# A change to a kernel

A Trainium2 kernel in Tile. Each change is traced through the code before it is run; then its result is given, and at the end why.

## The inputs

From the reference program:

~~~python
D_MODEL = 1024
BATCH = 1
SEQ = 512
DEPTH = 2
N_MIXERS = 2
RMS_EPS = 1e-6
GM_CHUNK = 128
GM_WIDTH = 2 * D_MODEL
GM_GROUPS = 8
GM_GROUP_DIM = GM_WIDTH // GM_GROUPS
RET_QK_DIM = 256
RET_HEADS = D_MODEL // RET_QK_DIM
RET_V_DIM = 2 * D_MODEL // RET_HEADS
RET_CHUNK = 128
ROPE_BASE = 10000.0
D_FF = 4 * D_MODEL
N_A = (DEPTH + 1) // 2
N_B = DEPTH // 2
kernel_name = "hybrid_gmlp_retention_trunk"
_drawn_inputs = setup_inputs
def setup_inputs(seed: int = 0) -> dict:
    key = jax.random.key(seed)
    ks = jax.random.split(key, 16)
    f32 = jnp.float32
    nrm = lambda k, shape, scale: jax.random.normal(k, shape, f32) * scale
    return {
        "x": nrm(ks[0], (BATCH, SEQ, D_MODEL), 1.0),
        "norm_mix_g": 1.0 + nrm(ks[1], (DEPTH, D_MODEL), 0.02),
        "norm_ffn_g": 1.0 + nrm(ks[2], (DEPTH, D_MODEL), 0.02),
        "a_w_in": nrm(ks[3], (N_A, D_MODEL, 2 * GM_WIDTH), D_MODEL ** -0.5),
        "a_b_in": nrm(ks[4], (N_A, 2 * GM_WIDTH), 0.02),
        "a_v_norm_g": 1.0 + nrm(ks[5], (N_A, GM_WIDTH), 0.02),
        "a_w_s": nrm(ks[6], (N_A, GM_GROUPS, GM_CHUNK, GM_CHUNK), GM_CHUNK ** -0.5),
        "a_b_s": 1.0 + nrm(ks[7], (N_A, GM_GROUPS, GM_CHUNK), 0.02),
        "a_w_out": nrm(ks[8], (N_A, GM_WIDTH, D_MODEL), GM_WIDTH ** -0.5),
        "b_w_in": nrm(ks[9], (N_B, D_MODEL, 2 * RET_HEADS * (RET_QK_DIM + RET_V_DIM)), D_MODEL ** -0.5),
        "b_head_norm_g": 1.0 + nrm(ks[10], (N_B, RET_HEADS * RET_V_DIM), 0.02),
        "b_w_out": nrm(ks[11], (N_B, RET_HEADS * RET_V_DIM, D_MODEL), (RET_HEADS * RET_V_DIM) ** -0.5),
        "mlp_w1": nrm(ks[12], (DEPTH, D_MODEL, D_FF), D_MODEL ** -0.5),
        "mlp_w2": nrm(ks[13], (DEPTH, D_FF, D_MODEL), D_FF ** -0.5),
        "final_norm_g": 1.0 + nrm(ks[14], (D_MODEL,), 0.02),
    }
def setup_inputs(seed=0):
    import zlib
    import numpy as np
    out = dict(_drawn_inputs(seed))
    spreads = {}
    factors = {'a_b_in': 2.947,
     'a_v_norm_g': 16.573,
     'a_b_s': 18.127,
     'b_head_norm_g': 147.601,
     'final_norm_g': 23.462,
     'norm_ffn_g': 4.578}
    for name, (base, spread) in spreads.items():
        noise = np.random.default_rng([zlib.crc32(name.encode()), seed]).standard_normal(out[name].shape)
        drawn = base * np.exp(spread * noise) if base else spread * noise
        out[name] = __import__('jax').numpy.asarray(drawn.astype(out[name].dtype))
    for name, factor in factors.items():
        out[name] = (out[name] * factor).astype(out[name].dtype)
    return out
~~~

## The kernel

This version passes the check below. Parts that the changes do not touch are left out, as marked.

~~~python
from contextlib import ExitStack
import numpy as np
import concourse.bass as bass
import concourse.tile as tile
from concourse import mybir
from concourse.masks import make_identity
from concourse._compat import with_exitstack
F32 = mybir.dt.float32
F32R = mybir.dt.float32r
I32 = mybir.dt.int32
AF = mybir.ActivationFunctionType
ALU = mybir.AluOpType
PSUM = bass.MemoryType.PSUM
P = 128
T = 512
D = 1024
KD = D // P
NT = T // P
FF = 4096
GW = 2048
H = 4
DK = 256
DV = 512
EPS = 1e-6
class Raw:
    def __init__(self, src, parts=1, adds=(), over=None):
        self.src, self.parts, self.tile, self.done = src, parts, None, 0
        self.adds, self.over, self.next, self.slot, self.split, self.uses = adds, over, None, None, 0, 0
        self.extra = True
        self.after = 0
        if over is not None:
            over.next = self
    def free(self):
        return self.split >= self.uses and (self.next is None or self.next.free())
class Piece:
    def __init__(self, raw, view, shape, raws=(), make=None, over=None):
        self.raws, self.view, self.shape = [raw, *raws], view, shape
        self.make, self.over = make, over
        self.src = self.hi = self.lo = None
def pieces_f(w, rows, cols):
    out = []
    for c in range(cols[0], cols[1], 256):
        raw = Raw(w[rows[0] : rows[1], c : c + 256].rearrange("(k p) n -> p k n", p=P))
        for i in range(2):
            out.append(Piece(raw, (slice(None), slice(None), slice(i * P, (i + 1) * P)), [P, 8, P]))
    return out
def pieces_t(w, rows, cols, parts=1):
    out = []
    for r in range(rows[0], rows[1], 512):
        raw = Raw(w[r : r + 512, cols[0] : cols[1]].rearrange("(k p) n -> p k n", p=P), parts)
        for i in range(2):
            out.append(Piece(raw, (slice(None), slice(2 * i, 2 * i + 2), slice(None)), [P, 2, 512]))
    return out
def pieces_o(w, rows, cols):
    out = []
    for c in range(cols[0], cols[1], 512):
        raw = Raw(w[rows[0] : rows[1], c : c + 512].rearrange("(k p) n -> p k n", p=P))
        for i in range(2):
            out.append(Piece(raw, (slice(None), slice(None), slice(i * 256, (i + 1) * 256)), [P, 4, 256]))
    return out
@with_exitstack
def trunk(ctx, tc, x, norm_mix_g, norm_ffn_g, a_w_in, a_b_in, a_v_norm_g, a_w_s, a_b_s, a_w_out,
# ... lines 63 to 65 left out
    keep = ctx.enter_context(tc.tile_pool(name="keep", bufs=1))
    wts = ctx.enter_context(tc.tile_pool(name="wts", bufs=3))
    bigp = ctx.enter_context(tc.tile_pool(name="bigp", bufs=17))
    work = ctx.enter_context(tc.tile_pool(name="work", bufs=2))
    psum = ctx.enter_context(tc.tile_pool(name="psum", bufs=6, space=PSUM))
    LOOK = 3
    extra = []
    def big(shape, dt, name):
        return bigp.tile(shape, dt, tag="big", name=name)
    def tmp(name, tag, bufs=2):
        return work.tile([P, T], F32, tag=tag, name=name, bufs=bufs)
    def zt(name):
        return tmp(name, "z", 4)
    def acc(name):
        return psum.tile([P, 512], F32, tag="acc", name=name, bufs=6)
    def mis(name):
        return psum.tile([P, 512], F32, tag="mis", name=name, bufs=2)
    def f32(ap):
        return ap.bitcast(F32)
    ident = keep.tile([P, P], F32, name="ident")
    onesr = keep.tile([P, P], F32R, name="onesr")
    rows = keep.tile([P, P], F32, name="rows")
    rows2 = keep.tile([16, P], F32, name="rows2")
    gT = keep.tile([P, 80], F32, name="gT")
    wide = keep.tile([P, D], F32, name="wide")
    rbc, r2bc = wide[:, 0:T], wide[:, T:D]
    r4 = keep.tile([P, NT], F32, name="r4")
    ssqv = keep.tile([P, NT, 4], F32, name="ssqv")
    rs4 = keep.tile([P, NT], F32, name="rs4")
    ssf = keep.tile([P, NT, 2], F32, name="ssf")
    ms0 = keep.tile([P, NT], F32, name="ms0")
    mhalf = keep.tile([P, 2 * NT], F32, name="mhalf")
    two = keep.tile([P, 64], F32, name="two")
    mone = keep.tile([P, NT], F32, name="mone")
    r2s = keep.tile([P, 2, NT], F32, name="r2s")
    ssh = keep.tile([P, H, NT], F32, name="ssh")
    msh = keep.tile([P, H, NT], F32, name="msh")
    rh = keep.tile([P, H, NT], F32, name="rh")
    keep.tile([P, 216], F32, name="fill")
# ... lines 105 to 122 left out
    MIX, FFN, VG, HG, BU = 0, 16, 32, 48, 64
# ... lines 124 to 126 left out
    def load_part(r):
        s = r.src.shape[1] // r.parts
        i = r.done
        nc.sync.dma_start(out=r.tile[:, i * s : (i + 1) * s, :], in_=r.src[:, i * s : (i + 1) * s, :])
        r.done += 1
    def place(r):
# ... lines 133 to 136 left out
        if used.count("own") < 2:
            r.slot = "own"
            return wts.tile(shape, F32, tag="raw", name=name, bufs=2)
# ... lines 140 to 165 left out
    def add_up(r):
        for src in r.adds:
            nc.gpsimd.dma_start(out=r.tile, in_=src, accum_op=ALU.add)
    def release():
        nonlocal hold
        held, hold = hold, None
        for r in held:
            add_up(r)
    def prep_tiles(i):
        p = order[i]
        p.hi = wts.tile(p.shape, F32R, tag="wH", name=f"wH{i}", bufs=4)
        p.lo = wts.tile(p.shape, F32R, tag="wL", name=f"wL{i}", bufs=3)
# ... lines 178 to 192 left out
    def lower(low):
        while pos["low"] < min(low, len(order)):
            p = order[pos["low"]]
            nc.vector.tensor_sub(out=p.lo, in0=p.src, in1=f32(p.hi))
            for r in p.raws:
                r.split += 1
            pos["low"] += 1
            load_raws()
    def launch(g):
        if next(g, "end") != "end":
            pending.append(g)
    def advance():
        for g in list(pending):
            if next(g, "end") == "end":
                pending.remove(g)
    def flush():
        while pending:
            advance()
    def refill():
        n = pos["done"]
        prep(n + (LOOK if n >= 4 else 1), n + (LOOK - 1 if n >= 4 else 1))
    def step(fn, *ps):
        for p in ps:
            order.append(p)
            for r in p.raws:
                if r not in raws:
                    r.extra = may["extra"]
                    raws.append(r)
            for r in p.raws:
                r.uses += 1
        steps.append((fn, ps))
    def do(fn):
        step(lambda: fn())
    def mm3(ps, ah, al, bh, bl, start, stop, resumed=False):
        for i, (a, b) in enumerate(((ah, bh), (ah, bl), (al, bh))):
            nc.tensor.matmul(ps, lhsT=a, rhs=b, start=start and i == 0, stop=stop and i == 2, skip_group_check=resumed)
    state = {}
    def norm_chunk(k, gcol):
        norm_split(k, gcol)
        squares(k, gcol)
    def fresh_h(k):
        if k % 4 == 0:
            for h, n in ((hH, "hH"), (hL, "hL")):
                t = big([P, 4, T], F32R, f"{n}{k}")
                h[k : k + 4] = [t[:, i, :] for i in range(4)]
    def norm_split(k, gcol):
        fresh_h(k)
        g = gT[:, gcol + k : gcol + k + 1]
        nc.vector.tensor_scalar_mul(hH[k], xT[k], g)
        nc.vector.scalar_tensor_tensor(out=hL[k], in0=xT[k], scalar=g, in1=f32(hH[k]), op0=ALU.mult, op1=ALU.subtract)
    def squares(k, gcol):
        if k == 0:
            state["ssq"] = tmp(f"ssq{gcol}", "ssq", 1)
            nc.scalar.activation(state["ssq"], xT[k], AF.Square)
        else:
            sq = tmp(f"sq{gcol}_{k}", "sq")
            nc.scalar.activation(sq, xT[k], AF.Square)
            nc.gpsimd.tensor_tensor(out=state["ssq"], in0=state["ssq"], in1=sq, op=ALU.add)
    def rsqrt(dst, a, n):
        nc.gpsimd.tensor_tensor(out=dst, in0=a, in1=mhalf[:, 0:n], op=ALU.pow)
    def over_tokens(v):
        return v.unsqueeze(2).broadcast_to([P, NT, P])
    def by_token(v):
        return v.rearrange("p (n j) -> p n j", j=P)
    diag_mask = ident.unsqueeze(1).broadcast_to([P, NT, P])
    def split(src, name, low=nc.vector):
        tag = "uz" if src.shape[1] == T else "small"
        hi, lo = [work.tile(list(src.shape), F32R, tag=tag, name=f"{name}_{i}", bufs=2) for i in range(2)]
        nc.scalar.copy(out=hi, in_=src)
        low.tensor_tensor(out=lo, in0=src, in1=f32(hi), op=ALU.subtract)
        return hi, lo
    def stats(ssq, dst, scale, name, power=mhalf):
        hi, lo = split(ssq, f"st_{name}", nc.gpsimd)
        yield
        ps = mis(f"st_{name}")
        nc.tensor.matmul(ps, lhsT=onesr, rhs=hi, start=True, stop=False)
        nc.tensor.matmul(ps, lhsT=onesr, rhs=lo, start=False, stop=True)
        own = tmp(f"own_{name}", "uz")
        a = work.tile([P, NT], F32, tag="ms", name=f"ms_{name}", bufs=2)
# ... lines 272 to 276 left out
    def by_half(v):
        return v.rearrange("p (n j) -> p n j", j=64)
    def wide_stats(ssq, dst, scale, name):
        hi, lo = split(ssq, f"st_{name}", nc.gpsimd)
        yield
        ps = mis(f"st_{name}")
        nc.tensor.matmul(ps, lhsT=onesr, rhs=hi, start=True, stop=False)
        nc.tensor.matmul(ps, lhsT=onesr, rhs=lo, start=False, stop=True)
        own = tmp(f"own_{name}", "uz")
        a, r = [work.tile([P, 8], F32, tag=t, name=f"{t}_{name}", bufs=1) for t in ("wa", "wr")]
# ... lines 287 to 292 left out
        part = work.tile([P, 8], F32R, tag="wp", name=f"wp_{name}", bufs=1)
        nc.scalar.copy(out=part, in_=r)
        nc.vector.tensor_sub(out=part[64:P, :], in0=r[64:P, :], in1=f32(part[64:P, :]))
        dg = work.tile([P, T], F32R, tag="uz", name=f"dg_{name}", bufs=2)
        nc.vector.tensor_tensor(out=by_half(dg), in0=mask, in1=f32(part).unsqueeze(2).broadcast_to([P, 8, 64]), op=ALU.mult)
        yield
        ps = mis(f"bc_{name}")
        nc.tensor.matmul(ps, lhsT=onesr, rhs=dg, start=True, stop=True)
        nc.scalar.copy(out=dst, in_=ps)
    def spread(src, dst, name):
        d = []
        for part in split(src, f"sp_{name}"):
            dg = work.tile([P, T], F32R, tag="uz", name=f"dg{len(d)}_{name}", bufs=2)
            nc.vector.tensor_tensor(out=by_token(dg), in0=diag_mask, in1=over_tokens(f32(part)), op=ALU.mult)
            d.append(dg)
        yield
        ps = mis(f"bc_{name}")
        nc.tensor.matmul(ps, lhsT=onesr, rhs=d[0], start=True, stop=False)
        nc.tensor.matmul(ps, lhsT=onesr, rhs=d[1], start=False, stop=True)
        nc.scalar.copy(out=dst, in_=ps)
    def norm(name, by_token=False):
        if by_token:
            yield from stats(state["ssq"], r4, 1.0 / D, name)
            yield from spread(r4, rbc, name)
        else:
            yield from wide_stats(state["ssq"], rbc, 1.0 / D, name)
    def norm_squares(name):
        yield from stats(state["ssq"], r2s[:, 0, :], 1.0 / D, name, mone)
        nc.vector.tensor_scalar(out=r2s[:, 1, :], in0=r2s[:, 0, :], scalar1=-1.0, scalar2=0.0, op0=ALU.mult, op1=ALU.add)
    def mm_f(p, ps, bH, bL, ks, last):
        for k in ks:
            mm3(ps, p.hi[:, k, :], p.lo[:, k, :], bH[k], bL[k], k == 0, k == last)
    def mm_o(p, t, ps, bH, bL):
        ts = slice(t * P, (t + 1) * P)
        for k in range(4):
            mm3(ps, p.hi[:, k, ts], p.lo[:, k, ts], bH[:, k, :], bL[:, k, :], k == 0, k == 3)
    def feat(p, bufs, evac, name, behind=None, bank=acc, first=False):
        def run(p):
            ps = bank(name)
            mm_f(p, ps, *bufs(), range(8), 7)
            advance()
            refill()
            if first:
                launch(evac(ps))
            if behind:
                behind()
            if not first:
                launch(evac(ps))
        step(run, p)
    def feat_late(p, q, bufs, evacs, name, cut, behind=None):
        def run(p, q):
            pa, pb = acc(f"{name}a"), acc(f"{name}b")
            flush()
            for ks in (range(cut), range(cut, 8)):
                for r, ps in ((p, pa), (q, pb)):
                    mm_f(r, ps, *bufs(), ks, 7)
            advance()
            refill()
            if behind:
                behind()
            launch(evacs[0](pa))
            launch(evacs[1](pb))
        step(run, p, q)
    def tokens(plist, bufs, evac, name, behind=None, last=None, banks=(acc,) * 4):
# ... lines 357 to 381 left out
    def hs():
        return hH, hL
    fresh = set()
    def seven(w, row, col, a, dst, name, plan=range(7), behind={}, after={}, last=None, apart=False, scaled=False, swap=False):
        def part(i, j):
            r, c = row + 512 * i, col + 512 * (1 - j if swap else j)
            return w[r : r + 512, c : c + 512].rearrange("(k p) n -> p k n", p=P)
# ... lines 389 to 394 left out
        BANK = "acbacda" if apart else "acbacaa"
        FIRST = (0, 1, 2, 5) if apart else (0, 1, 2)
        OUT = [[((0, 0), ALU.add)], [((1, 1), ALU.add)], [((0, 0), ALU.add)], [((0, 1), ALU.subtract)], [((0, 1), ALU.add)],
# ... lines 398 to 401 left out
        def add_to(m, n, t, op, bank):
            m, n = 2 * m + t, 1 - n if swap else n
            v, sign = dst[n][:, m, :], op == ALU.subtract
            if (n, m // 2) in fresh:
                nc.scalar.activation(v, bank, AF.Copy, scale=-1.0 if sign else 1.0)
            elif scaled:
                nc.vector.scalar_tensor_tensor(out=v, in0=bank, scalar=r2s[:, int(sign), m : m + 1], in1=v, op0=ALU.mult, op1=ALU.add)
            else:
                nc.vector.tensor_tensor(out=v, in0=v, in1=bank, op=op)
# ... lines 411 to 434 left out
        def ending(p, q):
            (m, n), op = OUT[plan[-1]][0]
            for t in range(2):
                bk = banks[BANK[plan[-1]]][t]
                for kk in range(4):
                    r = (p, q)[kk // 2]
                    mm3(bk, *parts[plan[-1]](kk, t), r.hi[:, kk % 2, :], r.lo[:, kk % 2, :], False, kk == 3, True)
                add_to(m, n, t, op, bk)
                last(t)
        def form(s):
            if s not in parts:
                parts[s] = a(s)
# ... lines 447 to 451 left out
    def half(v):
        return v.rearrange("p (k t) -> p k t", t=T // 2)
    def side_split(sp):
        return lambda k, t: tuple(sp[:, j, k, t * P : (t + 1) * P] for j in range(2))
    def side_acts(b, name):
        sums = {}
        def block(h, ts, c):
            return aF[b + h][:, 2 * c : 2 * c + 2, ts]
# ... lines 460 to 474 left out
        def make(s):
            sp = big([P, 2, 4, T // 2], F32R, f"sp{name}{s}")
            vs = []
            for c in range(2):
                vs.append(src(s, c))
                nc.scalar.copy(out=sp[:, 0, 2 * c : 2 * c + 2, :], in_=vs[c])
            for c in range(2):
                hi, lo = (sp[:, j, 2 * c : 2 * c + 2, :] for j in range(2))
                nc.vector.tensor_sub(out=lo, in0=vs[c], in1=f32(hi))
            return side_split(sp)
# ... lines 485 to 487 left out
        def g(k):
            return gT[:, gcol + k : gcol + k + 1]
        def scaled(c, k0, ts):
            t = half(sums["all"][:, 2 + c, :])
            for i in range(2):
                k = k0 + 2 * c + i
                nc.scalar.activation(t[:, i, :], xT[k][:, ts], AF.Copy, scale=g(k))
            return t
        def combine(out, c, k0, ts, t):
            for i in range(2):
                k = k0 + 2 * c + i
                nc.vector.scalar_tensor_tensor(out=out[:, i, :], in0=xT[k][:, ts], scalar=g(k), in1=t[:, i, :], op0=ALU.mult, op1=ALU.subtract)
# ... lines 500 to 533 left out
    def load_x(b, h=None):
        s = slice(0, 256) if h is None else slice(h * P, (h + 1) * P)
        nc.sync.dma_start(out=xr2[b // 2][:, b % 2, :, s], in_=xb[:, :, b * 256 + s.start : b * 256 + s.stop])
    def load_bias(j, t):
        bx[j] = t
        nc.sync.dma_start(out=t, in_=a_b_in[0, GW + 512 * j : GW + 512 * (j + 1)].partition_broadcast(P))
    def load_a():
        load_bias(0, r2bc)
        bx["ws"] = big([P, 2, 8, P], F32, "ws")
        nc.sync.dma_start(out=bx["ws"][:, 0], in_=a_w_s[0].rearrange("g t s -> t g s"))
    def columns(src, lo, hi):
        n = hi - lo
        ps = mis(f"g_t{lo}")
        nc.tensor.transpose(ps[:, 0:n], src[0:n, :], ident[0:n, 0:n])
        nc.vector.tensor_copy(gT[:, lo:hi], ps[:, 0:n])
    def x_chunk(k, first=None):
        ps = (mis, acc)[k // 2 % 2](f"xt{k}")
        for n in range(NT):
            nc.tensor.transpose(ps[:, n * P : (n + 1) * P], xr2[k // 4][:, k // 2 % 2, n, (k % 2) * P : (k % 2 + 1) * P], ident)
# ... lines 553 to 563 left out
    def ws_prep():
        w = bx["ws"]
        for i in range(2):
            ps = mis(f"wst{i}")
            for g in range(4):
                nc.tensor.transpose(ps[:, g * P : (g + 1) * P], w[:, 0, 4 * i + g, :], ident)
            nc.scalar.copy(out=w[:, 1, 4 * i : 4 * i + 4, :], in_=ps.rearrange("p (g t) -> p g t", t=P))
        nc.gpsimd.affine_select(out=w[:, 1], in_=w[:, 1], pattern=[[0, 8], [1, P]], compare_op=ALU.is_ge, fill=0.0, base=0, channel_multiplier=-1)
        bsh = bx["bs"] = w[:, 0]
        nc.sync.dma_start(out=bsh, in_=a_b_s[0].partition_broadcast(P))
    def evac_v(j):
        def ev(n, ps):
            if n == 0:
                v_raw[j] = big([P, NT, 512], F32, f"v{j}")
            z, v = zt(f"vz{j}_{n}"), v_raw[j][:, n, :]
            nc.vector.scalar_tensor_tensor(out=z, in0=ps, scalar=r4[:, n : n + 1], in1=bx[j], op0=ALU.mult, op1=ALU.add)
            nc.scalar.activation(v, z, AF.Gelu_apprx_tanh)
            for _ in range(2 + n if j == 0 else 0):
                yield
            nc.scalar.activation(z, v, AF.Square, accum_out=ssqv[:, n, j : j + 1])
        return ev
    def evac_part(j, ns):
        for n in ns:
            z, v = zt(f"vz{j}_{n}"), v_raw[j][:, n, :]
            nc.vector.scalar_tensor_tensor(out=v, in0=v, scalar=r4[:, n : n + 1], in1=bx[j], op0=ALU.mult, op1=ALU.add)
            nc.scalar.activation(v, v, AF.Gelu_apprx_tanh)
            nc.scalar.activation(z, v, AF.Square, accum_out=ssqv[:, n, j : j + 1])
    def v_stats():
        s = work.tile([P, NT], F32, tag="ms", name="ssv", bufs=2)
        a = work.tile([P, NT], F32, tag="ms2", name="msv", bufs=1)
        nc.vector.tensor_reduce(out=s, in_=ssqv, op=ALU.add, axis=mybir.AxisListType.X)
        nc.vector.tensor_scalar(out=a, in0=s, scalar1=1.0 / GW, scalar2=EPS, op0=ALU.mult, op1=ALU.add)
        rsqrt(rs4, a, NT)
        v_scale(0)
    def v_scale(j):
        for n in range(NT):
            v = v_raw[j][:, n, :]
            nc.scalar.activation(v, v, AF.Copy, scale=rs4[:, n : n + 1])
    def evac_u(f):
        def ev(ps):
            j, c = f // 4, f % 4
            if c == 0:
                gu[j] = big([P, 4, T], F32, f"gu{j}")
            while "rbc" not in state:
                yield
            z = zt(f"uz{f}")
            nc.vector.tensor_mul(z, ps, rbc)
            nc.scalar.activation(gu[j][:, c, :], z, AF.Gelu_apprx_tanh, bias=gT[:, BU + f : BU + f + 1])
        return ev
    def gate(f):
        j, c, g = f // 4, f % 4, f // 2
        ps = mis(f"sg{f}")
        for n in range(NT):
            nc.tensor.matmul(ps[:, n * P : (n + 1) * P], lhsT=v_raw[j][:, n, c * P : (c + 1) * P], rhs=bx["ws"][:, 1, g, :], start=True, stop=True)
# ... lines 618 to 636 left out
    def evac_x(gcol=None, scaled=False):
        def ev(i, ps):
            if scaled:
                t = tmp(f"xs{i}", "uz")
                nc.vector.tensor_mul(t, ps, r2bc)
                nc.vector.tensor_add(xT[i], xT[i], t)
            else:
                nc.vector.tensor_add(xT[i], xT[i], ps)
            if gcol is not None:
                norm_chunk(i, gcol)
        return ev
    def out_piece(p, i, h, name, gcol=None, between=None, behind=None, act=None, bank=acc, scaled=False):
        ev = evac_x(gcol, scaled)
        hi, lo = act or (yH, yL)
        def run(p):
            for t in range(2):
                ps = bank(f"{name}{h}_{i}{t}")
                mm_o(p, t, ps, hi[h], lo[h])
                if t == 1:
                    advance()
                    refill()
                    if behind:
                        behind()
                elif between:
                    between()
                ev(2 * i + t, ps)
        step(run, p)
    def nxt(g, times=1):
        return lambda: [next(g, None) for _ in range(times)]
    nrm = norm("mix0", True)
    vl = [pieces_t(win, (0, D), (GW + 512 * j, GW + 512 * (j + 1)), parts=4 if j == 0 else 1) for j in range(4)]
    accs0 = {}
    def two_chunks(i):
        prep(i + 2)
        for k in (2 * i + 2, 2 * i + 3):
            x_chunk(k)
        for k in (2 * i, 2 * i + 1):
            squares(k, MIX)
    def first_chunk(k):
        p = order[0]
        x_chunk(k, [lambda: nc.scalar.copy(out=p.hi[:, k, :], in_=p.raws[0].tile[:, k, :]),
                    lambda: nc.vector.tensor_sub(out=p.lo[:, k, :], in0=p.raws[0].tile[:, k, :], in1=f32(p.hi[:, k, :]))])
# ... lines 679 to 717 left out
    def U(j, i, f=None, behind=None, bank=acc):
        feat(ul[j][i], hs, evac_u(4 * j + i), f"u{j}_{i}", (lambda: gate(f)) if f is not None else behind, bank)
    def O(j, i, f=None):
        out_piece(ol[j][i], i, j, "o", FFN if j == 3 else None, behind=(lambda: gate(f)) if f is not None else None)
    def load_ahead():
        extra.extend(big([P, 2048], F32, f"morew{i}") for i in range(2))
        load_raws()
    def begin_v01():
        fresh.update((n, m) for n in range(2) for m in range(2))
        for j in (1, 2):
            vq[j - 1] = v_raw[j] = big([P, NT, 512], F32, f"v{j}")
    def rbc_ready():
        next(nrm, None)
        state["rbc"] = True
    def side_ahead():
        for j in (1, 2):
            load_bias(j, tmp(f"bv{j}", "uz"))
        form_w(1)
# ... lines 736 to 743 left out
    for what in "puupupuupupupup":
# ... lines 745 to 749 left out
        else:
            U(i // 4, i % 4, behind={0: rbc_ready, 1: side_ahead, 5: lambda: load_bias(3, r2bc)}.get(i), bank=mis if i in (0, 2) else acc)
            i += 1
    tokens(vl[3], hs, evac_v(3), "v3", {0: lambda: evac_part(1, (2, 3)), 1: ws_prep})
# ... lines 754 to 780 left out
    def evac_n(l, q, i):
        def ev(ps):
            b = 2 * q + i // 4
            if i % 4 == 0:
                aF[b] = big([P, 4, T], F32, f"aF{l}{q}_{i}")
            a = aF[b][:, i % 4, :]
            if l == 1:
                nc.scalar.activation(a, ps, AF.Relu)
                nc.scalar.activation(a, a, AF.Square)
                return iter(())
            return evac_0(ps, a, i)
        return ev
# ... lines 793 to 805 left out
    def split_a(l, i):
        b = 6 + i // 4
        if i % 4 == 0:
            aH[b] = big([P, 4, T], F32R, f"aH{l}_{i}")
            aL[b] = big([P, 4, T], F32R, f"aL{l}_{i}")
        h, lo, a = aH[b][:, i % 4, :], aL[b][:, i % 4, :], aF[b][:, i % 4, :]
        nc.scalar.copy(out=h, in_=a)
        nc.vector.tensor_sub(out=lo, in0=a, in1=f32(h))
    def last_acts():
        return tuple([d[j][:, c, :] for j in (6, 7) for c in range(4)] for d in (aH, aL))
    def dense(l, hooks):
# ... lines 817 to 821 left out
        for q in range(3 if l == 0 else 2):
# ... lines 823 to 826 left out
            for what in "upupupupuupuupp" if q == 2 else "upupupupupupupu":
# ... lines 828 to 830 left out
                    if q == 2 and j in (6, 7):
                        do(lambda js={6: (2, 3), 7: range(4, 8)}[j]: [split_a(l, i) for i in js])
                else:
                    feat(pl[i], hs, evac_n(l, q + 1, i), f"up{l}{q + 1}_{i}", bank=mis)
                    i += 1
                    if q == 2 and i == 8:
                        do(lambda: [split_a(l, i) for i in range(2)])
        if l == 0:
            do(lambda: extra.clear())
    def got_rbc(l, g):
        next(g, None)
        state["rbc", l] = True
    nrm_f0 = norm("ffn0")
    def tok0():
        for c in range(2):
            tok[c] = big([P, NT, 512], F32, f"ytok{c}")
        fresh.update((n, m) for n in range(2) for m in range(2))
    def down_last(gcol, ahead):
        pl = pieces_f(mlp_w2[0], (3072, 4096), (0, D))
        ev = evac_x(gcol)
        def back(i):
            ps = mis(f"yt{i}")
            for n in range(NT):
                nc.tensor.transpose(ps[:, n * P : (n + 1) * P], tok[i // 4][:, n, (i % 4) * P : (i % 4 + 1) * P], ident)
            nc.vector.tensor_add(xT[i], xT[i], ps)
        def evac(i):
            return lambda ps: (ev(i, ps), iter(()))[1]
        feat_late(pl[0], pl[1], last_acts, (evac(0), evac(1)), "dn0", 4, lambda: (back(0), back(1)))
        for i in range(2, 8):
            feat(pl[i], last_acts, evac(i), f"dn0_{i}", lambda i=i: back(i))
            if i in ahead:
                ahead[i]()
    do(tok0)
    dense(0, {2: nxt(nrm_f0), 3: nxt(nrm_f0), 4: nxt(nrm_f0), 5: lambda: got_rbc(0, nrm_f0)})
    do(flush)
    bw = b_w_in[0]
    QW, KW, VW, GWT = 0, H * DK, 2 * H * DK, 2 * H * DK + H * DV
    POFF = [0, 512, 896, 1152]
    tab, qk, vv, pp = {}, {}, {}, {}
    class Lazy(dict):
        def __init__(self, name):
            self.name = name
        def __missing__(self, n):
            self[n] = big([P, NT, DV], F32, f"{self.name}{n}")
            return self[n]
    vF, gF = [Lazy("vF0"), Lazy("vF2")], [Lazy("gF0"), Lazy("gF2")]
    def kept(make):
        made = {}
        def a(s):
            if s not in made:
                made[s] = make(s)
            return made[s]
        return a
    def side_f(name):
        hF = {}
        sums = side_acts(8, name)
        def whole(b):
            aF[8 + b] = hF[b] = big([P, 4, T], F32, f"hF{b}")
            for i in range(4):
                nc.vector.tensor_add(out=hF[b][:, i, :], in0=f32(hH[4 * b + i]), in1=f32(hL[4 * b + i]))
        def make(s):
            if s in (0, 2, 6):
                k0, t0 = {0: (0, 0), 2: (4, 0), 6: (4, 2)}[s]
                return lambda k, t: tuple(v[k0 + k][:, (t0 + t) * P : (t0 + t + 1) * P] for v in (hH, hL))
            return sums(s)
        return whole, make
    def twofold(c, dst, side, name, plan, hooks, swap=False):
        return seven(bw, 0, c, side, dst, name, plan, hooks, swap=swap)
    PLAN_G = (1, 4, 0, 3, 5, 2, 6)
    hooksV, hooksG = [{}, {}], [{}, {}]
    whole, make_f = side_f("x")
    sides = [kept(side_h(MIX + 8, "v")), kept(make_f)]
    tV, form_v, prodV = zip(*[twofold(VW + 1024 * i, vF[i], sides[i], "vw"[i], range(7), hooksV[i]) for i in range(2)])
    tG, form_g, prodG = zip(*[twofold(GWT + 1024 * i, gF[i], sides[i], "gj"[i], PLAN_G, hooksG[i], True) for i in range(2)])
    down_last(MIX + 8, {4: lambda: raws.append(tV[0])})
    nrm1 = norm("mix1", True)
    def values(h):
        return vF[h // 2][h % 2]
    def gates(h):
        return gF[h // 2][h % 2]
    def load_decay(h):
        tab[h] = tmp(f"dec{h}", "ssq", 1)
        nc.sync.dma_start(out=tab[h], in_=decay[:, h, :])
    def split_v(h, ns):
        if 0 in ns:
            vv[h] = [big([P, NT, DV], F32R, f"vv{n}{h}") for n in "HL"]
        for n in ns:
            hi, lo, v = vv[h][0][:, n, :], vv[h][1][:, n, :], values(h)[:, n, :]
            nc.scalar.activation(hi, v, AF.Copy, scale=r4[:, n : n + 1])
            nc.vector.scalar_tensor_tensor(out=lo, in0=v, scalar=r4[:, n : n + 1], in1=f32(hi), op0=ALU.mult, op1=ALU.subtract)
    def silu(h, ns):
        for n in ns:
            g = gates(h)[:, n, :]
            nc.scalar.activation(g, g, AF.Silu, scale=r4[:, n : n + 1])
    def rope(h, which, pa, pb):
        cos, sin = rbc, r2bc
        if which == 0:
            qk[h] = (big([P, 4, T], F32R, f"qkH{h}"), big([P, 4, T], F32R, f"qkL{h}"))
        while "tab" not in state:
            yield
        m = [zt(f"m{h}{which}{i}") for i in range(4)]
        nc.vector.tensor_mul(m[0], pa, cos)
        nc.vector.tensor_mul(m[3], pa, sin)
        nc.vector.tensor_mul(m[1], pb, sin)
        nc.vector.tensor_mul(m[2], pb, cos)
        nc.gpsimd.tensor_tensor(out=m[0], in0=m[0], in1=m[1], op=ALU.subtract)
        nc.gpsimd.tensor_tensor(out=m[2], in0=m[2], in1=m[3], op=ALU.add)
        yield
        if h == 0:
            yield
        for i, mm in ((0, m[0]), (1, m[2])):
            hi, lo = qk[h][0][:, 2 * which + i, :], qk[h][1][:, 2 * which + i, :]
            nc.scalar.copy(out=hi, in_=mm)
            nc.vector.tensor_sub(out=lo, in0=mm, in1=f32(hi))
    def qk_pieces(h, behind={}, banks=(acc, mis)):
        out = []
        for which in range(2):
            c0 = (QW, KW)[which] + h * DK
            pl = pieces_f(bw, (0, D), (c0, c0 + DK))
            got = []
            def evac(ps, which=which, got=got):
                got.append(ps)
                return rope(h, which, *got) if len(got) == 2 else iter(())
            for i in range(2):
                n = 2 * which + i
                out.append(lambda p=pl[i], evac=evac, n=n, bank=banks[which]: feat(p, hs, evac, f"qk{h}{n}", behind.get(n), bank, h > 0))
        return out
    def scores(h, j):
        if j == 0:
            pp[h] = (big([P, 1280], F32R, f"pH{h}"), big([P, 1280], F32R, f"pL{h}"))
        qh, ql = qk[h]
        n = T - j * P
        ps = mis(f"sc{h}{j}")
        js, iss = slice(j * P, (j + 1) * P), slice(j * P, T)
        for d in range(2):
            mm3(ps[:, :n], qh[:, 2 + d, js], ql[:, 2 + d, js], qh[:, d, iss], ql[:, d, iss], d == 0, d == 1)
        def gen():
            pm = tmp(f"pm{h}{j}", "sq")
            hi, lo = pp[h][0][:, POFF[j] : POFF[j] + n], pp[h][1][:, POFF[j] : POFF[j] + n]
            nc.vector.tensor_mul(pm[:, :n], ps[:, :n], tab[h][:, :n])
            nc.scalar.copy(out=hi, in_=pm[:, :n])
            yield
            nc.vector.tensor_sub(out=lo, in0=pm[:, :n], in1=f32(hi))
            if j == NT - 1 and h + 1 < H:
                load_decay(h + 1)
        launch(gen())
    def av(h, n):
        vhi, vlo = vv[h]
        ph, pl = pp[h]
        ps = mis(f"av{h}{n}")
        for j in range(n + 1):
            s = slice(POFF[j] + (n - j) * P, POFF[j] + (n - j + 1) * P)
            mm3(ps, ph[:, s], pl[:, s], vhi[:, j, :], vlo[:, j, :], j == 0, j == n)
        def gen():
            y, ss, ms, r = gates(h)[:, n, :], ssh[:, h, n : n + 1], msh[:, h, n : n + 1], rh[:, h, n : n + 1]
            nc.scalar.activation(tmp(f"sqh{h}{n}", "sq"), ps, AF.Square, accum_out=ss)
            nc.vector.tensor_tensor(out=y, in0=ps, in1=y, op=ALU.mult)
            yield
            nc.vector.tensor_scalar(out=ms, in0=ss, scalar1=1.0 / DV, scalar2=EPS, op0=ALU.mult, op1=ALU.add)
            rsqrt(r, ms, 1)
            nc.scalar.activation(y, y, AF.Copy, scale=r)
        launch(gen())
    def turned(h, c):
        if c == 0:
            yH[h] = big([P, 4, T], F32R, f"ryH{h}")
            yL[h] = big([P, 4, T], F32R, f"ryL{h}")
        ps = mis(f"yt{h}{c}")
        for n in range(NT):
            nc.tensor.transpose(ps[:, n * P : (n + 1) * P], gates(h)[:, n, c * P : (c + 1) * P], ident)
        g = gT[:, HG + 4 * h + c : HG + 4 * h + c + 1]
        hi, lo = yH[h][:, c, :], yL[h][:, c, :]
        nc.scalar.activation(hi, ps, AF.Copy, scale=g)
        nc.vector.scalar_tensor_tensor(out=lo, in0=ps, scalar=g, in1=f32(hi), op0=ALU.mult, op1=ALU.subtract)
    def o_pieces(h, behind={}, gcol=None):
        pl = pieces_o(b_w_out[0], (h * DV, (h + 1) * DV), (0, D))
        return [lambda i=i: out_piece(pl[i], i, h, "ro", gcol, between=behind.get((i, 0)), behind=behind.get(i)) for i in range(4)]
    def seq(*fns):
        return lambda: [f() for f in fns]
    def some(fn, h, ns):
        return lambda: [(advance(), fn(h, n)) for n in ns]
    def anew():
        fresh.update((n, m) for n in range(2) for m in range(2))
    def begin_values():
        anew()
        tab["raw"] = [zt(f"trg{i}") for i in range(2)]
        for i in range(2):
            nc.sync.dma_start(out=tab["raw"][i], in_=trig[:, i, :])
        form_v[0](0)
    def norm_ready():
        next(nrm1, None)
        nc.vector.tensor_mul(r2bc, tab["raw"][1], rbc)
        nc.vector.tensor_mul(rbc, tab["raw"][0], rbc)
        state["tab"] = True
        load_decay(0)
    def take(what, **of):
        left = {k: list(v) for k, v in of.items()}
        for w in what:
            left[w].pop(0)()
    hooksV[0].update({(0, 0): nxt(nrm1), (1, 0): norm_ready})
    do(begin_values)
    take("vqvqvqvqvvv", v=prodV[0], q=qk_pieces(0, {0: nxt(nrm1, 2)}, (mis, mis)))
    do(lambda: (extra.clear(), anew(), form_g[0](1)))
    raws.append(tG[0])
    hooksG[0].update({
        (4, 0): some(scores, 0, (0,)), (4, 1): some(scores, 0, (1,)), (0, 0): some(scores, 0, (2,)), (0, 1): some(scores, 0, (3,)),
        (3, 0): lambda: split_v(0, (0, 1)), (3, 1): lambda: split_v(0, (2, 3)),
        (2, 0): lambda: silu(0, range(4)),
        (2, 1): some(av, 0, (0, 1)), (6, 0): some(av, 0, (2,)), (6, 1): some(av, 0, (3,)),
    })
    take("gggqgqgqgqg", g=prodG[0], q=qk_pieces(1))
    take("qqqq", q=qk_pieces(2, {0: some(scores, 1, (0, 1)), 1: seq(some(scores, 1, (2, 3)), lambda: split_v(1, (0, 1))),
                                 2: seq(some(turned, 0, (0, 1)), lambda: (split_v(1, (2, 3)), silu(1, (0, 1)))), 3: seq(some(turned, 0, (2, 3)), lambda: silu(1, (2, 3)))}, (acc, acc)))
    take("oooo", o=o_pieces(0, {0: some(av, 1, (0, 1)), 1: some(av, 1, (2,)), 2: seq(some(av, 1, (3,)), lambda: whole(0)), 3: lambda: whole(1)}))
    raws.append(tV[1])
    tV[1].after = len(order) - 2
    do(lambda: (anew(), form_v[1](0)))
    hooksV[1].update({(0, 0): some(turned, 1, (0, 1)), (0, 1): some(turned, 1, (2, 3))})
    take("vovovoovvvv", v=prodV[1], o=o_pieces(1))
    do(lambda: (anew(), form_g[1](1)))
    raws.append(tG[1])
    hooksG[1].update({
        (4, 0): some(scores, 2, (0,)), (4, 1): some(scores, 2, (1,)), (0, 0): some(scores, 2, (2,)), (0, 1): some(scores, 2, (3,)),
        (3, 0): lambda: split_v(2, (0, 1)), (3, 1): lambda: split_v(2, (2, 3)),
        (2, 0): lambda: silu(2, range(4)),
        (2, 1): some(av, 2, (0, 1)), (6, 0): some(av, 2, (2,)), (6, 1): some(av, 2, (3,)),
    })
    take("gggqgqgqqgg", g=prodG[1], q=qk_pieces(3))
    do(lambda: (some(scores, 3, range(4))(), split_v(3, range(4)), silu(3, range(4))))
    do(lambda: some(turned, 2, range(4))())
    take("oooo", o=o_pieces(2, {0: some(av, 3, (0, 1)), 1: some(av, 3, (2, 3)), 2: some(turned, 3, (0, 1)), 3: some(turned, 3, (2, 3))}))
    take("oooo", o=o_pieces(3, {}, FFN + 8))
    may["extra"] = True
    def to_tokens(c, n):
        if n == 0:
            tok[c] = big([P, NT, 512], F32, f"xtok{c}")
        ps = mis(f"tt{c}{n}")
        for k in range(4):
            nc.tensor.transpose(ps[:, k * P : (k + 1) * P], xT[4 * c + k][:, n * P : (n + 1) * P], ident)
        nc.scalar.copy(out=tok[c][:, n, :], in_=ps)
    nrm_f1 = norm_squares("ffn1")
    def half_done(n, c):
        xv = tok[c][:, n, :]
        nc.scalar.activation(tmp(f"fsq{c}{n}", "sq"), xv, AF.Square, accum_out=ssf[:, n, c : c + 1])
        nc.vector.tensor_scalar(out=ms0[:, n : n + 1], in0=ssf[:, n, c : c + 1], scalar1=1.0 / D, scalar2=EPS, op0=ALU.mult, op1=ALU.add)
        nc.gpsimd.tensor_tensor(out=xv, in0=xv, in1=wide[:, 512 * c : 512 * (c + 1)], op=ALU.mult)
    fin = {}
    def total(n, c):
        nc.scalar.activation(tmp(f"fsq{c}{n}", "sq"), tok[c][:, n, :], AF.Square, accum_out=ssf[:, n, c : c + 1])
    def root(n, c):
        a, y = [work.tile([P, 1], F32, tag=f"f{i}", name=f"f{i}_{n}", bufs=2) for i in "ay"]
        nc.vector.scalar_tensor_tensor(out=a, in0=ssf[:, n, c : c + 1], scalar=1.0 / D, in1=ms0[:, n : n + 1], op0=ALU.mult, op1=ALU.add)
        rsqrt(y, a, 1)
        fin[n] = y
    def way_out(n, c):
        for i in (0, 1) if c is None else (c, 1 - c):
            cols, o = slice(512 * i, 512 * (i + 1)), zt(f"out{i}{n}")
            if i == c:
                nc.vector.scalar_tensor_tensor(out=o, in0=tok[i][:, n, :], scalar=fin[n], in1=wide[:, cols], op0=ALU.mult, op1=ALU.mult)
            else:
                nc.scalar.activation(o, tok[i][:, n, :], AF.Copy, scale=fin[n])
            (nc.sync if i == c or c is None else nc.scalar).dma_start(out=out[0, n * P : (n + 1) * P, cols], in_=o)
    def first_out():
        prep(len(order))
        for n in (0, 1):
            total(n, 1)
        for n in (0, 1):
            nc.gpsimd.tensor_tensor(out=tok[1][:, n, :], in0=tok[1][:, n, :], in1=wide[:, 512:D], op=ALU.mult)
        for n in (0, 1):
            root(n, 1)
        for n in (0, 1):
            way_out(n, None)
    def last_out(t):
        total(2 + t, 0)
        if t == 1:
            way_out(2, 0)
        root(2 + t, 0)
        if t == 1:
            way_out(3, 0)
    tt = {2: [(0, 0), (0, 1)], 3: [(0, 2)], 4: [(0, 3)], 5: [(1, 0)], 6: [(1, 1)], 7: [(1, 2), (1, 3)]}
    norms = {2: nxt(nrm_f1), 3: nxt(nrm_f1), 4: nxt(nrm_f1)}
    def behind_up0(i):
        for a in tt[i]:
            to_tokens(*a)
        if i in norms:
            norms[i]()
    def load_gain():
        nc.sync.dma_start(out=wide, in_=final_norm_g.partition_broadcast(P))
    dense(1, {i: (lambda i=i: behind_up0(i)) for i in tt})
    pl = pieces_f(mlp_w1[1], (0, D), (3072, 4096))
    hooks2, hooks3 = {}, {}
    _, form2, prod2 = seven(mlp_w2[1], 2048, 0, side_acts(4, "12"), tok, "12", (0, 1, 2, 3, 5, 4, 6), hooks2, scaled=True)
    t13, form3, prod3 = seven(mlp_w2[1], 3072, 0, side_acts(6, "13"), tok, "13", (1, 0, 2, 3, 4, 5, 6), hooks3, {
        2: lambda: [half_done(n, 0) for n in (0, 1)],
        4: lambda: prep(len(order), len(order) - 1),
        5: lambda: [half_done(n, 1) for n in (2, 3)],
    }, last_out, True, True)
    ahead = {5: lambda: form3(0), 6: lambda: form2(4), 7: lambda: form3(5)}
    hooks2.update({(5, 0): lambda: form3(1), (6, 0): lambda: form3(3)})
    hooks3.update({(1, 0): lambda: form3(2), (0, 0): lambda: form3(4), (3, 0): lambda: form3(6), (5, 0): first_out})
    do(lambda: form2(0))
    i = 0
    left = {"p": list(prod2), "P": list(prod3)}
    for what in "upupuupuupuuppPpPPPPPP":
        if what == "u":
            feat(pl[i], hs, evac_n(1, 3, i), f"up13_{i}", ahead.get(i), mis)
            i += 1
            if i == 5:
                raws.append(t13)
            if i == 8:
                do(load_gain)
                do(lambda: extra.append(big([P, 2048], F32, "more2")))
        else:
            left[what].pop(0)()
    for h in range(2):
        load_x(0, h)
        raws[0].tile = raws[0].tile or place(raws[0])
        load_part(raws[0])
    load_x(1)
    load_part(raws[0])
    load_part(raws[0])
    load_x(2)
    load_raws()
    load_x(3)
    for i in range(1, 5):
        nc.sync.dma_start(out=rows[(i - 1) * 16 : i * 16, :], in_=vecs[i])
    load_a()
    load_ahead()
    def warm_up(n):
        warm = mis("warm")
        for _ in range(n):
            nc.tensor.matmul(warm[:, 0:P], lhsT=ident, rhs=ident, start=True, stop=True)
    warm_up(5)
    columns(rows2, 0, 16)
    prep_tiles(0)
    first_chunk(0)
    warm_up(2)
    pos["piece"] = pos["low"] = raws[0].split = 1
    for fn, ps in steps:
        pos["done"] += len(ps)
        fn(*ps)
        refill()
    flush()
_INS = ["x", "norm_mix_g", "norm_ffn_g", "a_w_in", "a_b_in", "a_v_norm_g", "a_w_s", "a_b_s", "a_w_out",
        "b_w_in", "b_head_norm_g", "b_w_out", "mlp_w1", "mlp_w2", "final_norm_g"]
_OUTS = [((1, T, D), "float32")]
def _tables():
    f = np.float32
    lin = np.arange(DK // 2, dtype=f) * f(1.0 / (DK // 2 - 1))
    lin[-1] = 1.0
    inv = f(1.0) / np.power(10000.0, lin.astype(np.float64)).astype(f)
    ang = (np.arange(T, dtype=f)[:, None] * inv[None, :]).astype(np.float64)
    trig = np.stack([np.cos(ang).T, np.sin(ang).T], axis=1).astype(f)
    lg = np.log((f(1.0) - f(2.0) ** (f(-5.0) - np.arange(H, dtype=f))).astype(f)).astype(np.float64)
    diff = np.arange(T)[None, :] - np.arange(P)[:, None]
    dec = np.where(diff[None] >= 0, np.exp(lg[:, None, None] * np.maximum(diff, 0)[None]), 0.0)
    dec = (dec * DK**-0.5).astype(f).transpose(1, 0, 2)
    return np.ascontiguousarray(trig), np.ascontiguousarray(dec)
def kernel(**inputs):
    import concourse.bacc as _bacc
    import concourse.tile as _tile
    from concourse.bass_utils import run_bass_kernel_spmd as _run
    nc = _bacc.Bacc("TRN2", target_bir_lowering=False, num_devices=1)
    arrays, args = {}, []
    trig, dec = _tables()
    given = [(n, inputs[n]) for n in _INS] + [("trig", trig), ("decay", dec)]
    for name, a in given:
        a = np.ascontiguousarray(a)
        arrays[f"in_{name}_dram"] = a
        args.append(nc.dram_tensor(f"in_{name}_dram", a.shape, mybir.dt.from_np(a.dtype), kind="ExternalInput").ap())
    for i, (shape, dtype) in enumerate(_OUTS):
        dt = mybir.dt.from_np(np.dtype(dtype))
        args.append(nc.dram_tensor(f"out_{i}_dram", shape, dt, kind="ExternalOutput").ap())
    with _tile.TileContext(nc) as tc:
        trunk(tc, *args)
    r = _run(nc, [arrays], core_ids=[0])
    got = tuple(r.results[0][f"out_{i}_dram"] for i in range(len(_OUTS)))
    return got[0]
~~~

## The check

Each version is built for the chip and then run in the instruction-level simulator with its race detector on. The run must end, and the outputs must be finite and agree with the reference within bounds. A version can fail by a data race, a semaphore race, a deadlock, NaN or inf, wrong values, a read of memory that it has not written, or a refusal by the build. The simulator fills memory that was never written with NaN and refuses most reads of bytes that still belong to an earlier tile. Tile gives a tile its slot at its first write; tiles of one tag take their slots in the order in which the code first writes them, while other ready work may be reordered; a deadlock over slots is found when the kernel is built.

## Change 1, to the kernel above

~~~diff
--- before.py
+++ after.py
@@ -1028,7 +1028,7 @@
             left[w].pop(0)()
     hooksV[0].update({(0, 0): nxt(nrm1), (1, 0): norm_ready})
     do(begin_values)
-    take("vqvqvqvqvvv", v=prodV[0], q=qk_pieces(0, {0: nxt(nrm1, 2)}, (mis, mis)))
+    take("vqqvqvqvvvv", v=prodV[0], q=qk_pieces(0, {0: nxt(nrm1, 2)}, (mis, mis)))
     do(lambda: (extra.clear(), anew(), form_g[0](1)))
     raws.append(tG[0])
     hooksG[0].update({
~~~

### Trace

1. The diff has one hunk. In `take(...)` the string `"vqvqvqvqvvv"` becomes `"vqqvqvqvvvv"`. It alters the order in which the seven `prodV[0]` steps and four `qk_pieces(0)` steps are registered. It touches the order of `order` and `raws`, the tag `mis` (two PSUM slots, banks `(mis, mis)`), the tag `z`, `wide` (`rbc`, `r2bc`), `r4` and the generator `nrm1`.

2. Counts: the new string has v at positions 0, 3, 5, 7, 8, 9, 10 (seven) and q at 1, 2, 4, 6 (four). `left[w].pop(0)()` empties both lists exactly, so no IndexError and no dropped piece. New order: v0 q0 q1 v1 q2 v2 q3 v3 v4 v5 v6.

3. Weight order: `step` appends to `order` and `raws` as each step is registered, so consumption and preparation move together. q0 and q1 share one Raw (a 256-column block), now split in adjacent steps. Slot choice is in `place`, which is partly left out; nothing is concluded there.

4. Hooks of the norm. `hooksV[0]` holds `(0, 0): nxt(nrm1)` and `(1, 0): norm_ready`; q0 has `nxt(nrm1, 2)`. The keys follow the product number, so v0 makes call 1, q0 makes calls 2 and 3, and v1 makes call 4 through `norm_ready`. In the old order q1 came after v1; now it comes before.

5. q0, run by hand. `feat` takes `ps = mis("qk00")` and runs its matmuls. `first` is `h > 0`, False here, so `behind()` runs and then `launch(evac(ps))`. `got` has one entry, so an empty iterator is launched. `qk00` has no reader yet and holds one of two `mis` slots. Call 2 writes `st_mix1` in the other slot, which frees once its sums are read out.

6. q1, new position. `ps = mis("qk01")` takes the slot that `st_mix1` leaves. `got` reaches two, and `rope(0, 0, pa, pb)` is launched. It meets `while "tab" not in state: yield`. The only line that sets it is `state["tab"] = True` in `norm_ready`, which has not run. Both `mis` slots therefore hold tiles whose readers, `tensor_mul(m[0], pa, cos)` and its fellows, are still to come. In the old order `tab` was already set when this launch happened, and `bc_mix1` had been written beside `qk00` alone.

7. v1 next: `norm_ready` does `next(nrm1, None)`. Does this call need a `mis` slot? `spread` ends with `ps = mis(f"bc_{name}")`, two matmuls and `nc.scalar.copy(out=dst, in_=ps)` into `rbc`. The question is whether that tail runs in call 3 or call 4. Printed yields: one in `stats`, one in `spread`; five lines of `stats` are left out. With only these yields the tail would fall in call 3, inside q0, before q1 takes its bank, and v1 would need no `mis` tile.

8. Evidence on the left-out lines, short of a proof: `norm_squares` consists of `stats` and one vector op, and gets three calls at 2, 3, 4. One yield would need two calls; three calls fit two yields. `wide_stats` prints two yields yet `nrm_f0` gets four calls, with `got_rbc` making the last one before declaring `rbc` ready. `norm_ready` likewise calls `next` immediately before reading `rbc`. All fit one further yield in each body, which puts the `bc_mix1` tail in call 4.

9. Following call 4: `bc_mix1` is a third `mis` tile while `qk00` and `qk01` are live. Its first matmul must wait until one is released. Their release needs the rope multiplications, which read `rbc` and `r2bc` after `tensor_mul(r2bc, ..., rbc)` and `tensor_mul(rbc, ..., rbc)`; those need the copy out of `bc_mix1`. The ring is closed: bc slot, rope reads, table, bc. Reordering ready work cannot break it, since tiles of one tag are first written in code order and both data edges are true ones.

10. The tag `z`: `tab["raw"]` holds two of four; `rope` asks for four `m` tiles. The raw tiles are last read in `norm_ready`, before `rope` can resume, so this closes. `r4` is written in calls 2 or 3, before `split_v` in the next section; unaffected.

11. Weighing: no new operand and no unordered access appears, since Tile orders this kernel's conflicting accesses. The single serious finding is the slot cycle on `mis`, certain if the tail of `spread` falls in call 4, as the call counts indicate. If it fell in call 3 the version would probably pass. The forecast is a deadlock over the two `mis` slots, found at the build.

Verdict before the run: it deadlocks (chance of passing: 10 in 100).

### Result

The version deadlocked.

~~~text
DeadlockException: Deadlock detected!
Tile raw74_4772 (needed by I-4773, InstDMACopy from kernel.py::130) is waiting for a slot of tag 'raw' of pool 'wts' (bufs=2); all of that tag's slots are held by raw71_4535, raw72_4605.
Tile bc_mix1_4706 (needed by I-4707, InstMatmult from kernel.py::310) is waiting for a slot of tag 'mis' of pool 'psum' (bufs=2); all of that tag's slots are held by qk00_4610, qk01_4656.
If the tiles on a line above must be live at the same time, raise bufs= for their tag or give some of them another tag.
  line 1203, in kernel: with _tile.TileContext(nc) as tc:
~~~

## Trying a fix

Step 9 found this ring: `bc_mix1_4706` at I-4707 waits for `mis` (bufs=2), held by `qk00_4610` and `qk01_4656`. Line 310 confirms call 4, as step 8 inferred. The `raw` wait of `raw74_4772` behind `raw71_4535` and `raw72_4605` is likely its consequence.

~~~diff
--- before.py
+++ after.py
@@ -1022,4 +1022,5 @@
         nc.vector.tensor_mul(rbc, tab["raw"][0], rbc)
         state["tab"] = True
+        advance()
         load_decay(0)
     def take(what, **of):
@@ -1029,5 +1030,5 @@
     hooksV[0].update({(0, 0): nxt(nrm1), (1, 0): norm_ready})
     do(begin_values)
-    take("vqqvqvqvvvv", v=prodV[0], q=qk_pieces(0, {0: nxt(nrm1, 2)}, (mis, mis)))
+    take("vqqvqvqvvvv", v=prodV[0], q=qk_pieces(0, {0: nxt(nrm1, 3)}, (mis, mis)))
     do(lambda: (extra.clear(), anew(), form_g[0](1)))
     raws.append(tG[0])
~~~

Call 4 moves into q0, where only `qk00` is live, so `bc_mix1` precedes `qk01`; the call in `norm_ready` finds nothing left. The added `advance()` issues the rope reads before q2 asks for `mis`, and lets the advances of v1's second step and q2 finish the first four `z` tiles before the second rope needs them. The left-out placement of raws and the `big` count under the new order remain the risk, judged moderate to small. Chance of passing: 85 in 100.

The patched version passed the check.

The run confirms that the patch cures the fault for the check; the patched version was not run on a chip. Order `"vqqvqvqvvvv"` stays, but calls 3 and 4 of `nrm1` lose the gap between q0 and v1. Nothing tested the added `advance()` alone. "Line 310 confirms call 4" is false: that line only places the matmul in `spread`; the holders prove it. The `raw` reading stays unproven.

## Why change 1 failed

A slot of a tag comes free only after the last reader of its tile, so a tile that those readers depend on must get its slot before such waiting tiles hold every slot of the tag, or from another tag. This follows from the slot being taken at first write, and from `mis` having `bufs=2`.

In the passing kernel, `"vqvqv..."` placed v1 before q1, so of the two holders in the message only `qk00` had a `mis` slot when the broadcast bank was written.

On a chip. The build stops while the instructions are being ordered, so no program exists and nothing reaches a chip.

The trace in hindsight. The trace reached the real cause. Step 9 decided it, with steps 5 and 6 naming the two holders. The doubt in steps 7 and 8, whether the tail of `spread` falls in call 3 or call 4, is settled by the holders in the message: in call 3 the broadcast bank would have been written before q1 took its slot. An extra `next(g, None)` is harmless, so the call counts only bound the yields from above, and step 8 rightly claimed no proof. The patched version passed with that tail moved into q0, which agrees with steps 7 and 11 on an earlier tail.

To carry over. When a schedule string moves a step ahead of the hook that sets its consumer's flag, count the slots of its PSUM tag held by tiles still waiting on that flag, and check that the chain setting the flag can still get a slot for every tile of that tag that it needs.
